# A change to a kernel

A Trainium2 kernel in raw Bass. Each change is traced through the code before it is run; then its result is given, and at the end why.

## The inputs

From the reference program:

~~~python
D_MODEL = 1024
BATCH = 1
SEQ = 1024
DEPTH = 1
DEC_BATCH = 8
DEC_SEQ = 4
PAST_LEN = 8192
PAGE_SIZE = 128
MIX_WIDTH = D_MODEL
POOL_WIDTH = MIX_WIDTH // 2
CONV_WIDTH = MIX_WIDTH - POOL_WIDTH
POOL_WINDOWS = (2, 4, 8, 16)
N_POOL_GROUPS = len(POOL_WINDOWS)
POOL_GROUP = POOL_WIDTH // N_POOL_GROUPS
POOL_STATE = max(POOL_WINDOWS) - 1
CONV_KERNEL = 31
CONV_STATE = CONV_KERNEL - 1
N_IN = POOL_WIDTH + 2 * CONV_WIDTH
PEER_HEADS = 8
PEER_KEY_DIM = 256
PEER_HALF = PEER_KEY_DIM // 2
N_KEYS = 128
N_EXPERTS = N_KEYS * N_KEYS
PEER_TOPK = 16
PEER_BLOCK = 128
N_MOD = 6
EPS = 1e-6
kernel_name = 'hybrid_pool_conformer_peer_adaln_step'
_drawn_inputs = setup_inputs
def setup_inputs(seed: int = 0) -> dict:
    key = jax.random.key(seed)
    ks = jax.random.split(key, 24)
    f32 = jnp.float32
    nrm = lambda k, shp, s: (jax.random.normal(k, shp, f32) * s).astype(f32)
    D = D_MODEL
    return {
        'x_prompt': nrm(ks[0], (BATCH, SEQ, D), 1.0),
        'x_sample': nrm(ks[1], (DEC_BATCH, DEC_SEQ, D), 1.0),
        'state_pool': nrm(ks[2], (DEPTH, DEC_BATCH, POOL_STATE, POOL_WIDTH), 1.0),
        'state_conv': nrm(ks[3], (DEPTH, DEC_BATCH, CONV_STATE, CONV_WIDTH), 0.5),
        'c_prompt': nrm(ks[4], (BATCH, D), 1.0),
        'c_sample': nrm(ks[5], (DEC_BATCH, D), 1.0),
        'w_ada': nrm(ks[6], (DEPTH, D, N_MOD * D), 0.5 * D ** -0.5),
        'b_ada': nrm(ks[7], (DEPTH, N_MOD * D), 0.02),
        'g_norm1': 1.0 + nrm(ks[8], (DEPTH, D), 0.05),
        'g_norm2': 1.0 + nrm(ks[9], (DEPTH, D), 0.05),
        'w_in': nrm(ks[10], (DEPTH, D, N_IN), D ** -0.5),
        'b_in': nrm(ks[11], (DEPTH, N_IN), 0.02),
        'w_pool': nrm(ks[12], (DEPTH, N_POOL_GROUPS, POOL_GROUP, POOL_GROUP), POOL_GROUP ** -0.5),
        'pool_scale': 1.0 + nrm(ks[13], (DEPTH, POOL_WIDTH), 0.1),
        'conv_w': nrm(ks[14], (DEPTH, CONV_KERNEL, 1, CONV_WIDTH), CONV_KERNEL ** -0.5),
        'conv_b': nrm(ks[15], (DEPTH, CONV_WIDTH), 0.02),
        'ln_g': 1.0 + nrm(ks[16], (DEPTH, CONV_WIDTH), 0.05),
        'ln_b': nrm(ks[17], (DEPTH, CONV_WIDTH), 0.02),
        'w_out': nrm(ks[18], (DEPTH, MIX_WIDTH, D), MIX_WIDTH ** -0.5),
        'b_out': nrm(ks[19], (DEPTH, D), 0.02),
        'w_query': nrm(ks[20], (DEPTH, D, PEER_HEADS * PEER_KEY_DIM), D ** -0.5),
        'sub_keys': nrm(ks[21], (DEPTH, PEER_HEADS, 2, N_KEYS, PEER_HALF), PEER_HALF ** -0.5),
        'u_table': nrm(ks[22], (DEPTH, N_EXPERTS, D), D ** -0.5),
        'v_table': nrm(ks[23], (DEPTH, N_EXPERTS, D), PEER_HEADS ** -0.5),
        'g_final': 1.0 + nrm(jax.random.fold_in(key, 99), (D,), 0.05),
    }
def setup_inputs(seed=0):
    import zlib
    import numpy as np
    out = dict(_drawn_inputs(seed))
    spreads = {}
    factors = {'g_norm2': 4.178,
     'b_in': 2.816,
     'pool_scale': 2.735,
     'conv_b': 8.0,
     'ln_g': 6.482,
     'ln_b': 21.447,
     'b_out': 6.887}
    for name, (base, spread) in spreads.items():
        noise = np.random.default_rng([zlib.crc32(name.encode()), seed]).standard_normal(out[name].shape)
        drawn = base * np.exp(spread * noise) if base else spread * noise
        out[name] = __import__('jax').numpy.asarray(drawn.astype(out[name].dtype))
    for name, factor in factors.items():
        out[name] = (out[name] * factor).astype(out[name].dtype)
    return out
~~~

## The kernel

This version passes the check below. Parts that the changes do not touch are left out, as marked.

~~~python
from contextlib import ExitStack
import concourse.bass as bass
from concourse import mybir
F32 = mybir.dt.float32
U32 = mybir.dt.uint32
ALU = mybir.AluOpType
ACT = mybir.ActivationFunctionType
AX = mybir.AxisListType.X
P = 128
D = 1024
KC = D // P
T = 1024
NB = T // P
NS = 8
TS = 4
S = NS * TS
NT = T + S
# ... lines 18 to 29 left out
CH = 4
NCH = P // CH
LAG = NCH // 2
V_LAG = LAG + 1
NSG = S // 4
PARTS = 4
PK = H * K // PARTS
# ... lines 37 to 41 left out
LAST = NB - 1
IN_PSUM = 6
MORE = 6
U_LATE, V_LATE = 756, 720
SB = NB
# ... lines 47 to 74 left out
def rows(b):
    return P if b < NB else S
SCORES = [(0, 0), (1, 0), (2, 0), (0, 1), (1, 1), (2, 1), (3, 0), (3, 1)]
# ... lines 78 to 102 left out
def mixer_steps(g):
# ... lines 104 to 113 left out
    for n, bl in enumerate(PASSES[g]):
# ... lines 115 to 117 left out
        for b in bl:
            if b != SB:
                out += [("gap", 1), ("norm", b)]
        out += [("gap", 2)] + [("turn2", b) for b in bl if b != SB]
        if SB in bl:
            out += [("gap", 3), ("norm", SB), ("gap", 2), ("turn2", SB)]
# ... lines 124 to 126 left out
def lay_out():
    slots = [[] for _ in range((NB + 1) * NCH)]
    load = [0] * len(slots)
    scored = {}
    def cost(i):
        if i[0] in COST_BLOCK:
            return COST_BLOCK[i[0]] * sum(rows(b) for b in GROUPS[i[1]]) / P
        return COST.get(i[0], 0) / (2 if i[0] == "q" and i[2] == SB else 1)
    def fill(items, at, room):
        last = at
        for i in items:
# ... lines 138 to 142 left out
            while load[at] >= (9 if at < LAG else room):
                if LAG <= at < NCH:
                    load[at + 1] += load[at] - room
                at += 1
            slots[at].append(i)
            load[at] += cost(i)
            last = at
            if i[0] == "s":
                scored["last"], scored[i[1:]] = at, at + 1
                for h in range(2):
                    slots[at + h].append(("best", *i[1:], h))
        return at
    def spread(items, s0, s1):
        n = sum(1 for i in items if i[0] == "top")
        at, last = float(s0), s0
        for i in items:
# ... lines 159 to 164 left out
            if i[0] == "turn" and (last - V_LAG) % LAG > LAG - 5:
                last = at = last + LAG - (last - V_LAG) % LAG
            slots[last].append(i)
            if i[0] == "top":
                step, left = max(s1 - at, 1) / n, PIECES - 1 - i[3]
                if i[1] == 0 and left:
                    step = min(step, max(NCH * i[2] - 4 - at, 0) / left) if i[2] else step
# ... lines 172 to 177 left out
    for g in range(1, NG):
        steps = mixer_steps(g) + [("gap", 1)] + query_steps(g)
        if SB in GROUPS[g]:
# ... lines 181 to 184 left out
    last = 0
    for b in range(1, NB + 1):
        last = spread(top_steps([(part, b) for part in range(PARTS)]), max(last, 24 + 30 * (b - 1)), min(24 + 30 * b, NB * NCH - 3))
    return slots
def build(nc, x_prompt, x_sample, state_pool, state_conv, c_prompt, c_sample, w_ada, b_ada, g_norm1, g_norm2,
# ... lines 190 to 196 stand in the diff
            return ctx.enter_context(nc.sbuf_tensor(name, shape, dt))
        def sem(name):
            return ctx.enter_context(nc.semaphore(name))
        banks = [ctx.enter_context(nc.psum_tensor(f"bank{i}", [P, D], F32)) for i in range(4)]
        ps = [b[:, h * HALF:(h + 1) * HALF] for b in banks for h in range(2)]
        acc = [ps[0:2] for b in range(NB)] + [ps[4:6]]
        h2_bank = {b: banks[1 + i % 2] for i, b in enumerate(range(IN_PSUM, NB + 1))}
# ... lines 204 to 219 left out
        gt1 = sb("gt1", [P, D])
        mod2 = sb("mod2", [P, 4, D])
        S2, A2, GT2 = range(3)
        gfin = mod2[:, 3]
# ... lines 224 to 227 left out
        bout = hbuf[0:1, KC * MAXN - D:KC * MAXN]
        mixt = sb("mixt", [P, 2 * G, MAXN])
        h2t = [hbuf[:, i * D:(i + 1) * D].rearrange("p (k t) -> p k t", k=KC) for i in range(3)]
        h2t.append(hbuf[:, 3 * D:3 * D + KC * S].rearrange("p (k t) -> p k t", k=KC))
# ... lines 232 to 236 left out
        BS0, BS1 = 3 * (BX + MAXP), 3 * (BX + MAXP) + G * NS * (BX + TS)
        box_as = hbuf[:, BS0:BS1].rearrange("p (g b n) -> p g b n", g=G, b=NS)
        box_bs = hbuf[:, BS1:BS1 + 3 * NS * (BX + TS)].rearrange("p (g b n) -> p g b n", g=3, b=NS)
        zc = sb("zc", [P, G, CS + MAXP])
        zp = sb("zp", [P, G, PS + MAXP])
        zcs = sb("zcs", [P, G, NS, CS + TS])
        zps = sb("zps", [P, G, NS, PS + TS])
        dring = sb("dring", [P, 8, P])
        xr = sb("xr", [P, 2, D])
        sst = sb("sst", [P, 2, 4])
        nst = sb("nst", [P, 2, 4])
        u_ring = sb("u_ring", [P, NU, D])
# ... lines 249 to 254 stand in the diff
        s_mem = sb("s_mem", [P, 4, 4, NKEY])
        tops = sb("tops", [P, PARTS, 2, 4 * K])
        work = sb("work", [P, 2 * K * K])
        comb, comb_rep, s_rep = work[:, 0:K * K], work[:, K * K:2 * K * K], work[:, K * K:K * K + NKEY]
# ... lines 259 to 287 left out
        more += [m.rearrange("p a (b n) -> p (a b) n", n=HALF) for m in (h2[:, :, :], mod2[:, GT2:GT2 + 2, :])]
# ... lines 289 to 292 left out
        csil, prow, cwrow = h2[0:NR, 1, :], h2[0:36, 0, 0:P], h2[0:CK * G, 0, P:2 * P]
        sprow, scrow = xr[0:NS * PS, 1, 0:GW], xr[0:NS * CS // 2, 0, :].rearrange("p (h n) -> p h n", h=2)
# ... lines 295 to 315 left out
                return batch_no(g, 0, 0)
            return batch_no(g, (last - 8) // CK, (last - 8) % CK // 4) + 1
        c_in, par_in, wp_in, key_in, bada_in, g2_in, gfin_in = (
            sem(n) for n in ("c_in", "par_in", "wp_in", "key_in", "bada_in", "g2_in", "gfin_in"))
# ... lines 320 to 333 stand in the diff
        mod_ps, mod_taken, modt_ps, modt_ready, row_ps, row_taken = (
            sem(n) for n in ("mod_ps", "mod_taken", "modt_ps", "modt_ready", "row_ps", "row_taken"))
        bada_zero, x_zero = sem("bada_zero"), sem("x_zero")
        xss, xstd, xn_ready, xt_ps, xt_taken, xs_ready = (
            sem(n) for n in ("xss", "xstd", "xn_ready", "xt_ps", "xt_taken", "xs_ready"))
        proj_ps, sig_ready, glu_done, hp_ready = (sem(n) for n in ("proj_ps", "sig_ready", "glu_done", "hp_ready"))
        diag_ready, diag_used, conv_taken, box_ready, pool_ps, pool_taken, head_ready = (
            sem(n) for n in ("diag_ready", "diag_used", "conv_taken", "box_ready", "pool_ps", "pool_taken", "head_ready"))
        mean_ps, xc_ready, sq_ready, var_ps, lnstd_ready, yn_ready, cm_ready = (
            sem(n) for n in ("mean_ps", "xc_ready", "sq_ready", "var_ps", "lnstd_ready", "yn_ready", "cm_ready"))
        zs_ps, zs_ready, new_ready, st_ps, st_ready = (sem(n) for n in ("zs_ps", "zs_ready", "new_ready", "st_ps", "st_ready"))
        mix_ps, x1_ready, ss_done, std_done, h2_ready, h2_ps, h2t_ready = (
            sem(n) for n in ("mix_ps", "x1_ready", "ss_done", "std_done", "h2_ready", "h2_ps", "h2t_ready"))
        out_used, q_used, q_ps, qt_ready, s_ps, s_taken, s_used, top_ready, exp_ready, found = (
            sem(n) for n in ("out_used", "q_used", "q_ps", "qt_ready", "s_ps", "s_taken", "s_used", "top_ready", "exp_ready", "found"))
        h2_up = sem("h2_up")
        eidt_ps, eidt_ready, fold_ready, s0_used = sem("eidt_ps"), sem("eidt_ready"), sem("fold_ready"), sem("s0_used")
        u_free, v_free, gel_ready, act_ready, act_ps, act_taken, x_ready, acc_free, fin_ss, fin_std, y_ready = (
            sem(n) for n in ("u_free", "v_free", "gel_ready", "act_ready", "act_ps", "act_taken", "x_ready", "acc_free", "fin_ss", "fin_std", "y_ready"))
# ... lines 353 to 355 left out
        turned = [sum(1 for s_ in range(V_LAG + LAG * i) for step in steps[s_] if step[0] == "turn") for i in range(2 * NB)]
        turned.append(2 * NB + 1)
        def halves(s):
            return min(max((s - V_LAG) // LAG + 1, 0), 2 * NB)
        def v_chunk(s):
            return divmod(s - V_LAG, NCH) if 0 <= s - V_LAG < NB * NCH else None
        def s_at(part, b):
            return s_two[:, SCORE_NO[part, b] % 2] if b > 1 else s_mem[:, part] if b else s0[:, part]
        TOP_MEM = {2: 4, 3: 0, 4: 1, 5: 2, 6: 3, 7: 4, SB: 0}
        def best(part, b):
            if b < 2:
                return sv[:, :, :], si[:, :, :]
# ... lines 368 to 373 stand in the diff
            i = GROUPS[GROUP_OF[b]].index(b)
            return i * P, rows(b)
        def h2_cols(b):
            return h2t[3] if b == SB else h2t[GROUPS[GROUP_OF[b]].index(b)]
# ... lines 378 to 383 left out
        def all_cols(g):
            return sum(rows(b) for b in GROUPS[g])
# ... lines 386 to 398 left out
        for bs in GROUPS:
            XUSE += ([("state", 0), ("state", 1)] if SB in bs else []) + [("x", b) for b in bs] + [("x1", b) for b in bs]
        XNO = {use: i for i, use in enumerate(XUSE)}
        transfers = [[] for _ in range((NB + 1) * NCH)]
        for s_, todo in enumerate(steps):
            for step in todo:
                kind = step[0]
                if kind == "state":
                    transfers[s_] += [("xr", XNO["state", i] + 2) for i in range(2)]
                elif kind == "x":
                    transfers[s_].append(("xr", XNO["x", step[1]] + 2))
                elif kind == "in" and step[2:] == (2, 1, G - 1):
                    transfers[s_].append(("bout", step[1]))
                elif kind == "add":
                    transfers[s_ + 1].append(("x1", step[1]))
# ... lines 414 to 420 stand in the diff
                    transfers[s_ + 1].append(("xr", XNO["x1", step[1]] + 2))
                elif kind == "state_out":
                    transfers[s_ + 1].append(("state", step[1]))
        transfers[12].append(("mod",))
# ... lines 425 to 435 left out
        V_LAST, U_ALL = LAST * P + CH * (LAG + NSG + 1), NB * P + NSG * CH
# ... lines 437 to 439 left out
        u_spots = [u_ring[:, i] for i in range(NU)] + [wide[:, i * D:(i + 1) * D] for i in range(4)] + [tall[:, i * D:(i + 1) * D] for i in range(2)]
        v_spots = [v_ring[:, i] for i in range(NV)] + [flat_keys[:, i * D:(i + 1) * D] for i in range(2)]
        v_spots += [xr[:, 0], xr[:, 1], gt1[:, :], tall[:, 2 * D:3 * D]]
# ... lines 443 to 461 left out
        def mod_row(eng, out, n, r, count, ready):
            src = mod_dram[2 * n:2 * n + 2].rearrange("n (j q) c -> q n j c", q=S)[r]
            eng.dma_start(out.rearrange("p (n j c) -> p n j c", n=2, j=4), src.unsqueeze(0).broadcast_to([count, 2, 4, P])).then_inc(ready, 16)
# ... lines 465 to 470 left out
        def row_half(n):
            out = {2: gt1, 3: mod2[:, S2], 4: mod2[:, A2], 5: mod2[:, GT2]}[n // 2]
# ... lines 473 to 475 left out
        def _(sp):
# ... lines 477 to 480 left out
            def xr_load(i):
                use, b = XUSE[i]
                if i >= 2:
                    was, a = XUSE[i - 2]
                    if was == "state":
                        sp.wait_ge(zs_ps, 1)
                    elif was == "x":
# ... lines 488 to 497 stand in the diff
                                     state_conv[0].rearrange("(h b) s n -> (b s) h n", h=2)).then_inc(xr_in[i % 2], 16)
                    else:
                        sp.dma_start(xr[0:NS * PS, i % 2, 0:GW], state_pool[0].rearrange("b s n -> (b s) n")).then_inc(xr_in[i % 2], 16)
                else:
                    src = x_prompt[0, b * P:(b + 1) * P, :] if b < NB else x_sample.rearrange("b t d -> (b t) d")
                    sp.dma_start(xr[0:rows(b), i % 2], src).then_inc(xr_in[i % 2], 16)
            def bout_load(g):
                sp.wait_ge(proj_ps, projected_at(g, 2, G - 1))
                sp.dma_start(bout, b_out).then_inc(bout_in, 16)
            def x1_store(b):
                sp.wait_ge(x1_ready, b + 1)
# ... lines 509 to 531 stand in the diff
                for i in range(2):
                    sp.wait_ge(mod_stored[i], 16 * 3)
                for r in range(NS):
                    mod_row(sp, gt1[r * TS:(r + 1) * TS, :], 2, 1 + r, TS, gt1s_in)
            def sample_mod2():
                sp.wait_ge(h2_ready, NB)
                for r in range(NS):
                    for a, n in ((S2, 3), (A2, 4)):
                        mod_row(sp, mod2[r * TS:(r + 1) * TS, a], n, 1 + r, TS, mod2s_in)
            def state_store(s):
                sp.wait_ge(st_ready, s + 1)
# ... lines 543 to 546 left out
                else:
                    for b in range(NS):
                        if s == 2:
                            sp.dma_start(pool_sample[0, b, PS - TS:PS, :], st_out[b * TS:(b + 1) * TS, 2]).then_inc(st_stored, 16)
                        else:
                            sp.dma_start(conv_sample[0, b, CS - TS:CS, :], st_out[b * TS:(b + 1) * TS, 3]).then_inc(st_stored, 16)
            def last_modulations():
# ... lines 554 to 556 left out
                sp.dma_start(gfin, g_final.rearrange("(a d) -> a d", a=1).broadcast_to([P, D])).then_inc(gfin_in, 16)
                sp.wait_ge(mod_last, 16 * 2)
                sp.wait_ge(row_ps, 8)
                y_load(0)
# ... lines 561 to 570 left out
            for row, n_rows, src in ((0, 12, b_in), (12, 4, conv_b), (16, 4, ln_g), (20, 4, ln_b), (24, 4, pool_scale), (28, 8, g_norm1)):
                sp.dma_start(prow[row:row + n_rows, :], src[0].rearrange("(c p) -> c p", p=P)).then_inc(par_in, 16)
# ... lines 573 to 595 left out
            sp.dma_start(pool_sample[0, :, 0:PS - TS, :], state_pool[0, :, TS:PS, :]).then_inc(st_stored, 16)
            sp.dma_start(conv_sample[0, :, 0:CS - TS, :], state_conv[0, :, TS:CS, :]).then_inc(st_stored, 16)
            for s, todo in enumerate(transfers):
                for t in todo:
                    if t[0] == "xr":
                        xr_load(t[1])
                    elif t[0] == "bout":
                        bout_load(t[1])
# ... lines 604 to 610 stand in the diff
                        sample_gt1()
                    elif t[0] == "mod2":
                        sample_mod2()
# ... lines 614 to 633 stand in the diff
        def _(pool):
            pool.memset(bada[:, :, :], 0.0)
            pool.memset(g2q[:, :, :], 0.0)
            pool.drain().then_inc(bada_zero, 1)
# ... lines 638 to 659 left out
            def first_boxes():
                pool.wait_ge(hp_ready, G)
                a, b, z, n = box_a, box_b, zp, BX + prompt_cols(0)
                pool.tensor_tensor(a[:, :, 0:n], z[:, :, 1:n + 1], z[:, :, 0:n], ALU.add)
                pool.drain()
                pool.tensor_tensor(b[:, :, 2:n], a[:, 1:4, 2:n], a[:, 1:4, 0:n - 2], ALU.add)
                pool.drain()
                pool.tensor_tensor(a[:, 2:4, 6:n], b[:, 1:3, 6:n], b[:, 1:3, 2:n - 4], ALU.add)
                pool.drain()
                pool.tensor_tensor(b[:, 2:3, 14:n], a[:, 3:4, 14:n], a[:, 3:4, 6:n - 8], ALU.add)
                pool.drain()
                for w, k in ((box_a, 0), (box_b, 1)):
                    m = w[:, 0:3:2, BX:BX + 16]
                    last = pool.tensor_tensor(m, m, inv[:, k:k + 3:2, :], ALU.mult)
# ... lines 674 to 680 left out
            def u_fetch(b, k):
# ... lines 682 to 687 left out
                if n == U_LATE:
                    pool.wait_ge(q_ps, len(SCORES))
                if n >= U_LATE + NU:
                    pool.wait_ge(u_free, n - NU - MORE + 1)
                elif NU <= n < U_LATE:
                    pool.wait_ge(u_free, n - NU + 1)
# ... lines 694 to 697 left out
            def v_fetch(b, i):
# ... lines 699 to 704 left out
                if n == 4:
                    pool.wait_ge(s0_used, 1)
                if n == V_LATE:
                    pool.wait_ge(s_ps, len(SCORES))
# ... lines 709 to 715 stand in the diff
                    pool.wait_ge(v_free, n - NV - NU - 2 * MORE + 1)
                elif n >= V_LATE + NV:
                    pool.wait_ge(v_free, n - NV - MORE + 1)
                elif NV <= n < V_LATE:
# ... lines 720 to 725 left out
            for p in range(NB + 1):
                for c in range(NCH):
# ... lines 728 to 730 left out
                    if v_chunk(p * NCH + c):
                        b, vc = v_chunk(p * NCH + c)
# ... lines 733 to 737 left out
        def _(act):
            act.wait_ge(c_in, 32)
            act.activation(csil, csil, ACT.Silu).then_inc(csil_ready, 1)
            def diagonals(g, c, q):
# ... lines 742 to 746 left out
                for j in range(4 * q, min(4 * q + 4, CK)):
                    last = act.activation(diag_at(g, c, j), ident[:, :], ACT.Copy, scale=cw[:, j, c:c + 1])
                last.then_inc(diag_ready, 1)
            def x_root(b):
                act.wait_ge(xss, b + 1)
                n = rows(b)
                act.activation(sst[0:n, b % 2, 1:2], sst[0:n, b % 2, 0:1], ACT.Sqrt, bias=eps_c[0:n, :], scale=1.0 / D).then_inc(xstd, 1)
            def x_columns(b):
# ... lines 755 to 760 left out
                if b == SB:
                    last = act.activation(h1t[:, :, t0:t0 + S], ps[pair(b)[0]][:, 0:KC * S].rearrange("p (k t) -> p k t", k=KC), ACT.Copy)
                last.then_inc(xt_taken, 1)
            def projected(g, m, c):
# ... lines 765 to 770 left out
                else:
# ... lines 772 to 774 left out
                    if all_cols(g) > np:
                        last = act.activation(zps[:, c, :, PS:PS + TS], bank[:, np:np + S].rearrange("p (b t) -> p b t", b=NS),
# ... lines 777 to 785 left out
            def pooled(g, c):
                act.wait_ge(pool_ps, g * G + c + 1)
                np = prompt_cols(g)
                last = act.activation(mixt[:, c, 0:np], ps[4 + c % 2][:, 0:np], ACT.Copy, scale=psc[:, c:c + 1])
                if all_cols(g) > np:
                    last = act.activation(mixt[:, c, np:np + S], ps[7][:, P + c * S:P + (c + 1) * S], ACT.Copy, scale=psc[:, c:c + 1])
# ... lines 792 to 804 left out
            def row_take(n):
                act.wait_ge(row_ps, n - 3)
                act.activation(row_half(n), ps[ROW_BANK[n]][:, :], ACT.Copy).then_inc(row_taken, 1)
            def h2_root(b):
                act.wait_ge(ss_done, b + 1)
                n = rows(b)
                act.activation(nst[0:n, b % 2, 1:2], nst[0:n, b % 2, 0:1], ACT.Sqrt, bias=eps_c[0:n, :], scale=1.0 / D).then_inc(std_done, 1)
            def h2_columns(b):
                act.wait_ge(h2_ps, b + 1)
                for h in range(2 if b < NB else 0):
                    last = act.activation(h2_cols(b)[:, 4 * h:4 * h + 4, :], ps[pair(b)[h]][:, :].rearrange("p (a t) -> p a t", a=4), ACT.Copy)
                if b == SB:
                    last = act.activation(h2_cols(b), ps[pair(b)[0]][:, 0:KC * S].rearrange("p (k t) -> p k t", k=KC), ACT.Copy)
                last.then_inc(h2t_ready, 1)
            def query(part, b):
                i, n = SCORE_NO[part, b], rows(b)
# ... lines 821 to 823 left out
                act.activation(qt[:, i % 2, :, 0:n], q_bank(b)[:, 0:4 * n].rearrange("p (a t) -> p a t", a=4), ACT.Copy).then_inc(qt_ready, 1)
            def take_scores(part, b):
# ... lines 826 to 828 left out
                act.activation(s_at(part, b), ps[7][:, :].rearrange("p (a m) -> p a m", a=4), ACT.Copy).then_inc(s_taken, 1)
# ... lines 830 to 833 left out
            def state_rows(s):
                act.wait_ge(st_ps, s + 1)
                n = (PS, CS, S, S)[s]
                act.activation(st_out[0:n, s], ps[2 + s % 2][0:n, :], ACT.Copy).then_inc(st_ready, 1)
            def gelu(b, part):
                act.wait_ge(u_free, b * P + (part + 1) * PK)
                g = dot[:, b % 2, part * PK:(part + 1) * PK]
                act.activation(g, g, ACT.Gelu).then_inc(gel_ready, 1)
            def take_weights(b, h):
# ... lines 843 to 846 left out
                act.activation(actt[:, :], ps[6][:, P:2 * P], ACT.Copy).then_inc(act_taken, 1)
            def spread(b, i):
# ... lines 849 to 855 left out
                if b < NB:
                    src = actt[:, :].rearrange("p (j a q) -> p j a q", j=4, a=2)[:, :, :, 8 * (i % 2):8 * (i % 2) + 8]
                    act.activation(spots[0:HK2, :, :, 0], src[0:HK2, :, 0], ACT.Copy)
                    act.activation(spots[HK2:P, :, :, 16], src[HK2:P, :, 1], ACT.Copy).then_inc(x_ready, 1)
                else:
# ... lines 861 to 870 stand in the diff
                act.activation(st[:, 3:4], st[:, 2:3], ACT.Sqrt, bias=eps_c[:, :], scale=1.0 / D).then_inc(fin_std, 1)
            def next_tile(*used):
                i = tile_after(*used)
                if i is not None:
                    act.wait_ge(*tile_used(BEFORE[i]))
                    act.dma_start(places[PLACE[i]], tile_source(i)).then_inc(w_at[PLACE[i]], 16)
            def keys(i):
                act.wait_ge(key_ps, i + 1)
                act.activation(keyt[:, 4 * i:4 * i + 4, :], ps[7 - i % 2][:, :].rearrange("p (a m) -> p a m", a=4), ACT.Copy).then_inc(key_ready, 1)
# ... lines 880 to 889 left out
            for m in (0, 2):
# ... lines 891 to 895 left out
                if m == 0:
# ... lines 897 to 900 left out
                    for c, w in enumerate(WIN):
                        act.activation(wpw[:, c, :], wpn[:, c, :], ACT.Copy, scale=1.0 / w)
                    act.drain()
                    act.activation(wpn[:, :, :], wpn[:, :, :], ACT.Copy, scale=-1.0).then_inc(wp_ready, 1)
# ... lines 905 to 926 left out
            for part, b in SCORES[:2 * PARTS]:
# ... lines 928 to 932 left out
            for p in range(NB + 1):
                for c in range(NCH):
                    if v_chunk(p * NCH + c):
                        b, vc = v_chunk(p * NCH + c)
# ... lines 937 to 944 left out
                    if p == 0 and c == LAG - 3:
                        act.wait_ge(mod_taken, 12)
                        act.activation(xflat, act_w[:, 0:1].broadcast_to([P, 2 * 4 * XW]), ACT.Copy)
# ... lines 948 to 951 left out
                    if c == V_LAG and p:
# ... lines 953 to 957 left out
                    for step in steps[p * NCH + c]:
# ... lines 959 to 996 left out
                                query(part, b)
                        elif kind == "s":
                            take_scores(*step[1:])
                        elif kind == "exp":
# ... lines 1001 to 1007 stand in the diff
        def _(dve):
            def modulation(n):
                dve.wait_ge(mod_ps, 2 * n + 2)
# ... lines 1011 to 1017 left out
                last = dve.tensor_tensor(m, ps[n % 2][:, 0:P], bada[:, n], ALU.add)
                if n in (8, 9):
                    dve.drain()
                    last = dve.scalar_tensor_tensor(out=m, in0=m, scalar=1.0, in1=g2q[:, n - 8], op0=ALU.add, op1=ALU.mult)
                last.then_inc(mod_taken, 1)
            def norm_x(b):
                n = rows(b)
                x, s = xr_at("x", b)[0:n], sst[0:n, b % 2]
                xr_wait(dve, "x", b)
                dve.tensor_tensor_reduce(scratch[0:n, :], x, x, 1.0, 0.0, ALU.mult, ALU.add, s[:, 0:1]).then_inc(xss, 1)
# ... lines 1028 to 1030 left out
                dve.tensor_scalar(x, x, s[:, 2:3], None, ALU.mult).then_inc(xn_ready, 1)
# ... lines 1032 to 1038 left out
            def sample_columns():
                t0, n = cols(SB)
                dve.wait_ge(xt_taken, SB + 1)
                shape = [P, KC, NS, TS]
                hs = h1t[:, :, t0:t0 + n].rearrange("p k (b t) -> p k b t", b=NS)
                dve.tensor_tensor(hs, hs, modt[:, 1, :, 1:NR].unsqueeze(3).broadcast_to(shape), ALU.mult)
                dve.drain()
                dve.tensor_tensor(hs, hs, modt[:, 0, :, 1:NR].unsqueeze(3).broadcast_to(shape), ALU.add).then_inc(xs_ready, 1)
            def states():
                dve.wait_ge(zs_ps, 1)
                for c in range(G):
                    n = NS * PS
# ... lines 1051 to 1054 left out
            def glu(g, c):
# ... lines 1056 to 1058 left out
                last = dve.scalar_tensor_tensor(out=zc[:, c, CS:CS + np], in0=bank[:, 0:np], scalar=bi[:, 4 + c:5 + c],
                                                in1=mixt[:, G + c, 0:np], op0=ALU.add, op1=ALU.mult)
                if SB in GROUPS[g]:
                    last = dve.scalar_tensor_tensor(out=zcs[:, c, :, CS:CS + TS], in0=bank[:, np:np + S].rearrange("p (b t) -> p b t", b=NS),
                                                    scalar=bi[:, 4 + c:5 + c],
                                                    in1=mixt[:, G + c, np:np + S].rearrange("p (b t) -> p b t", b=NS),
                                                    op0=ALU.add, op1=ALU.mult)
                last.then_inc(glu_done, 1)
            def boxes(g):
                dve.wait_ge(hp_ready, g * G + G)
                todo = [(box_a, box_b, zp, BX + prompt_cols(g))]
                if SB in GROUPS[g]:
                    todo.append((box_as, box_bs, zps, BX + TS))
                for a, b, z, n in todo:
                    dve.tensor_tensor(a[..., 0:n], z[..., 1:n + 1], z[..., 0:n], ALU.add)
                    dve.drain()
                    dve.tensor_tensor(b[..., 2:n], a[:, 1:4, ..., 2:n], a[:, 1:4, ..., 0:n - 2], ALU.add)
                    dve.drain()
                    dve.tensor_tensor(a[:, 2:4, ..., 6:n], b[:, 1:3, ..., 6:n], b[:, 1:3, ..., 2:n - 4], ALU.add)
                    dve.drain()
                    last = dve.tensor_tensor(b[:, 2:3, ..., 14:n], a[:, 3:4, ..., 14:n], a[:, 3:4, ..., 6:n - 8], ALU.add)
                last.then_inc(box_ready, 1)
            def taps(c0, c1):
                np = prompt_cols(0)
                for j in range(CK):
                    for c in range(c0, c1):
                        m, z, w = mixt[:, G + c, 0:np], zc[:, c, j:j + np], cw[:, j, c:c + 1]
                        if j == 0:
                            dve.tensor_scalar(m, z, w, cb[:, c:c + 1], ALU.mult, ALU.add)
                        else:
                            last = dve.scalar_tensor_tensor(out=m, in0=z, scalar=w, in1=m, op0=ALU.mult, op1=ALU.add)
# ... lines 1090 to 1101 left out
            def scale(g):
# ... lines 1103 to 1107 left out
                dve.tensor_tensor(m, m, rs[:, 0:n].unsqueeze(1).broadcast_to([P, G, n]), ALU.mult).then_inc(yn_ready, 1)
            def add_x(b):
                n = rows(b)
# ... lines 1111 to 1114 left out
                else:
                    dve.wait_ge(gt1s_in, 16 * NS)
                xr_wait(dve, "x1", b)
                for h in range(2):
                    dve.tensor_tensor(scratch[0:n, h * HALF:(h + 1) * HALF], ps[pair(b)[h]][0:n, :], gt1[0:n, h * HALF:(h + 1) * HALF], ALU.mult)
                dve.drain()
                dve.tensor_tensor(x, x, scratch[0:n, :], ALU.add).then_inc(x1_ready, 1)
                dve.drain()
                dve.tensor_tensor_reduce(scratch[0:n, :], x, x, 1.0, 0.0, ALU.mult, ALU.add, nst[0:n, b % 2, 0:1]).then_inc(ss_done, 1)
                dve.drain()
            def norm(b):
                n = rows(b)
                x, h = xr_at("x1", b)[0:n], norm_tile(b)
                if b < NB:
                    dve.wait_ge(row_taken, 6)
                else:
                    dve.wait_ge(mod2s_in, 16 * NS * 2)
# ... lines 1132 to 1138 stand in the diff
                dve.drain()
                dve.tensor_tensor(h, h, mod2[0:n, S2], ALU.add).then_inc(h2_ready, 1)
                dve.drain()
            def top16(vals, idx, src, rep):
# ... lines 1143 to 1160 left out
            def pair_top(part, b, j):
                vals = best(part, b)[0]
                dve.tensor_tensor(comb.rearrange("p (a b) -> p a b", a=K), vals[:, 2 * j].unsqueeze(2).broadcast_to([P, K, K]),
                                  vals[:, 2 * j + 1].unsqueeze(1).broadcast_to([P, K, K]), ALU.add)
                dve.drain()
                top16(fv[:, j], fpos[:, j], comb, comb_rep)
            def key_numbers(a):
# ... lines 1168 to 1171 left out
                dve.tensor_tensor(hot[:, :, :, :], hot[:, :, :, :], sif[:, a:4:2, :].unsqueeze(2).broadcast_to(shape), ALU.mult)
                dve.drain()
                dve.tensor_reduce(keyno[:, a], hot[:, :, :, :], AX, ALU.add)
                dve.drain()
            def piece(part, b, i):
                g = gate[:, b % RING, 2 * part:2 * part + 2, :]
                where = slice(part * PK, (part + 1) * PK)
# ... lines 1179 to 1201 left out
                else:
                    key_numbers(1)
                    e = eidf[:, b % 3, where]
                    dve.scalar_tensor_tensor(out=e.rearrange("p (a k) -> p a k", a=2),
                                             in0=keyno[:, 0], scalar=float(NKEY), in1=keyno[:, 1], op0=ALU.mult, op1=ALU.add)
                    dve.drain()
                    dve.tensor_copy(eid[:, b % RING, where], e)
                    dve.drain().then_inc(found, 1)
            def normalise(part, b):
                g = gate[:, b % RING, 2 * part:2 * part + 2, :]
                dve.wait_ge(exp_ready, TOP_NO[part, b] + 1)
                dve.tensor_reduce(fsum[:, 0:2], g, AX, ALU.add)
# ... lines 1214 to 1216 left out
                dve.tensor_tensor(g, g, fsum[:, 0:2].unsqueeze(2).broadcast_to([P, 2, K]), ALU.mult)
# ... lines 1218 to 1227 left out
                    dve.tensor_copy(eidt[:, b % RING, 0:S], ps[6][:, 0:S]).then_inc(eidt_ready, 1)
            def new_states():
                dve.wait_ge(q_ps, len(SCORES))
                for a, (z, n) in enumerate(((zps, PS), (zcs, CS))):
# ... lines 1232 to 1249 stand in the diff
                if b < NB:
                    dve.wait_ge(gel_ready, PARTS * b + 2 * h + 2)
                    if b:
                        dve.wait_ge(act_ps, 2 * b + h - 1)
                    where = slice(h * HK2, (h + 1) * HK2)
                    dve.tensor_tensor(act_w[:, where], dot[:, b % 2, where],
                                      gate[:, b % RING, h * H // 2:(h + 1) * H // 2].rearrange("p h k -> p (h k)"), ALU.mult)
                else:
# ... lines 1258 to 1261 left out
                    for q in range(4):
                        part, where = slice(q * S, (q + 1) * S), slice(q * PK, (q + 1) * PK)
                        dve.tensor_tensor(act_w[part, where], dot[part, b % 2, 0:PK],
                                          gate[part, b % RING, 2 * q:2 * q + 2, :].rearrange("p h k -> p (h k)"), ALU.mult)
                dve.drain().then_inc(act_ready, 1)
            def finish(b):
                dve.wait_ge(v_free, P * (b + 1) if b < NB else P * NB + S)
                dve.wait_ge(gfin_in, 16)
                if b < NB:
                    dve.wait_ge(row_taken, 8)
                else:
                    dve.wait_ge(gt2_in, 16 * TS)
# ... lines 1274 to 1287 stand in the diff
            dve.wait_ge(bada_in, 16 * 4)
            modulation(0)
            norm_x(0)
            modulation(1)
# ... lines 1292 to 1301 left out
            dve.scalar_tensor_tensor(out=modt[:, 1], in0=m[:, KC:2 * KC, 0:NR], scalar=1.0, in1=g1t.unsqueeze(2).broadcast_to([P, KC, NR]),
                                     op0=ALU.add, op1=ALU.mult).then_inc(modt_ready, 1)
# ... lines 1304 to 1318 left out
            for p in range(NB + 1):
                for c in range(NCH):
                    if p < NB or c < NSG:
                        chunk(p, c)
                    slot = p * NCH + c - DVE_LAG
                    for step in steps[slot] if slot >= 0 else []:
# ... lines 1325 to 1332 left out
                        elif kind == "x" and step[1] == SB:
# ... lines 1334 to 1342 left out
                        elif kind == "add":
# ... lines 1344 to 1351 left out
                            normalise(*step[1:])
                        elif kind == "turned":
                            transposed_numbers(*step[1:])
                        elif kind == "state_out" and step[1] == 0:
# ... lines 1356 to 1361 stand in the diff
                        weigh(p, 0)
                    if p and c == V_LAG:
                        finish(p - 1)
                    if p == NB and c == NSG:
                        weigh(NB, 0)
                    if p == LAST and c == NCH - 1:
                        for q in range(4):
                            dve.tensor_copy(eids[q * S:(q + 1) * S, :], eid[q * S:(q + 1) * S, SB % RING, q * PK:(q + 1) * PK])
# ... lines 1370 to 1372 left out
        def _(pe):
# ... lines 1374 to 1410 left out
            def x_turned(b):
                pe.wait_ge(xn_ready, b + 1)
                n = rows(b)
                if SB in GROUPS[GROUP_OF[b]]:
# ... lines 1415 to 1421 left out
            def project(g, m, h, c):
# ... lines 1423 to 1426 left out
                elif m == 0 and c == 0:
                    pe.wait_ge(xt_taken, GROUPS[g][-1] + 1)
                    if SB in GROUPS[g]:
# ... lines 1430 to 1487 left out
            def mix(b, p, i, h):
# ... lines 1489 to 1492 left out
                if first and b == GROUPS[g][0]:
                    if g:
                        pe.wait_ge(bout_in, 16 * g)
# ... lines 1496 to 1509 left out
            def h2_turned(b):
                pe.wait_ge(h2_ready, b + 1)
# ... lines 1512 to 1516 left out
                last.then_inc(h2_ps, 1)
            def query(part, b, h):
# ... lines 1519 to 1522 left out
                elif h == 0 and part:
                    pe.wait_ge(qt_ready, SCORE_NO[part - 1, b] + 1)
# ... lines 1525 to 1532 left out
            def scores(part, b):
                i = SCORE_NO[part, b]
                pe.wait_ge(qt_ready, i + 1)
# ... lines 1536 to 1568 left out
            def states_out(s):
# ... lines 1570 to 1572 left out
                if s >= 2:
                    pe.wait_ge(st_ready, s - 1)
# ... lines 1575 to 1718 left out
def kernel(**inputs):
# ... lines 1720 to 1725 left out
    for name in _INS:
        a = _np.ascontiguousarray(inputs[name])
        arrays[f"in_{name}_dram"] = a
        args.append(nc.dram_tensor(f"in_{name}_dram", a.shape, _mybir.dt.from_np(a.dtype), kind="ExternalInput").ap())
    for i, shape in enumerate(_OUTS):
        args.append(nc.dram_tensor(f"out_{i}_dram", shape, _mybir.dt.float32, kind="ExternalOutput").ap())
# ... lines 1732 to 1734 left out
~~~

## The check

Each version is built for the chip and then run in the instruction-level simulator with its race detector on. The run must end, and the outputs must be finite and agree with the reference within bounds. A version can fail by a data race, a semaphore race, a deadlock, NaN or inf, wrong values, a read of memory that it has not written, or a refusal by the build. The simulator fills memory that was never written with NaN and refuses most reads of bytes that still belong to an earlier tile.

## Change 1, to the kernel above

~~~diff
--- before.py
+++ after.py
@@ -190,7 +190,7 @@
           w_in, b_in, w_pool, pool_scale, conv_w, conv_b, ln_g, ln_b, w_out, b_out, w_query, sub_keys,
           u_table, v_table, g_final, y_prompt, y_sample, pool_prompt, conv_prompt, pool_sample, conv_sample):
     x1_dram = nc.dram_tensor("x1_scratch", [NT, D], F32, kind="Internal").ap()
-    h2_dram = nc.dram_tensor("h2_scratch", [NB + 1, P, D], F32, kind="Internal").ap()
+    h2_dram = nc.dram_tensor("h2_scratch", [S, D], F32, kind="Internal").ap()
     mod_dram = nc.dram_tensor("mod_scratch", [12, P, P], F32, kind="Internal").ap()
     with ExitStack() as ctx:
         def sb(name, shape, dt=F32):
@@ -249,6 +249,7 @@
         v_ring = sb("v_ring", [P, NV, D])
         h2 = sb("h2", [P, 2, D])
         y = sb("y", [P, D])
+        root = sb("root", [P, NB])
         scratch = sb("scratch", [P, D])
         st = sb("st", [P, 6])
         qt = sb("qt", [P, 2, 4, P])
@@ -320,14 +321,15 @@
         w_at = [sem(f"w_at{i}") for i in range(len(places))]
         xr_in = [sem(f"xr_in{i}") for i in range(2)]
         bout0_in = sem("bout0_in")
-        bout_in, gt1s_in, mod2s_in, gt2_in, h2_in, y_in = (
-            sem(n) for n in ("bout_in", "gt1s_in", "mod2s_in", "gt2_in", "h2_in", "y_in"))
+        bout_in, gt1s_in, mod2s_in, gt2_in, h2_in, mod2p_in = (
+            sem(n) for n in ("bout_in", "gt1s_in", "mod2s_in", "gt2_in", "h2_in", "mod2p_in"))
+        y_in = [sem(f"y_in{i}") for i in range(2)]
         u_in = [sem(f"u_in{i}") for i in range(NU + MORE)]
         v_in = [sem(f"v_in{i}") for i in range(NV + MORE)]
         mod_stored = [sem(f"mod_stored{i}") for i in range(2)]
         mod_last = sem("mod_last")
         x1_stored = [sem(f"x1_stored{i}") for i in range(2)]
-        h2_stored = [sem(f"h2_stored{i}") for i in range(2)]
+        h2_stored = sem("h2_stored")
         st_stored, y_stored = sem("st_stored"), sem("y_stored")
         const_ready, csil_ready, ct_ps, ct_ready, par_ps, par_ready, key_ps, key_ready, wp_ready = (
             sem(n) for n in ("const_ready", "csil_ready", "ct_ps", "ct_ready", "par_ps", "par_ready", "key_ps", "key_ready", "wp_ready"))
@@ -368,6 +370,8 @@
             q = TOP_MEM[b]
             m = tops[:, part] if q == 4 else s_mem[:, q].rearrange("p a m -> p (a m)").rearrange("p (r v k) -> p r v k", r=PARTS, v=2)[:, part]
             return m[:, 0].rearrange("p (a k) -> p a k", a=4), m[:, 1].bitcast(U32).rearrange("p (a k) -> p a k", a=4)
+        def y_at(b):
+            return y[:, :] if b == 0 or b % 2 else h2[:, 0]
         def norm_tile(b):
             return h2[:, b] if b < 2 else xr_at("x1", b)[0:rows(b)]
         def cols(b):
@@ -414,7 +418,8 @@
                     if step[1] == LAST:
                         transfers[s_ + 1].append(("gt1",))
                 elif kind == "norm":
-                    transfers[s_ + 2].append(("h2", step[1]))
+                    if step[1] == SB:
+                        transfers[s_ + 2].append(("h2",))
                     if step[1] == LAST:
                         transfers[s_ + 2].append(("mod2",))
                 elif kind == "turn2" and step[1] < LAST:
@@ -488,10 +493,7 @@
                         sp.wait_ge(xt_ps, a + 1)
                     else:
                         sp.wait_ge(h2_ps, a + 1)
-                        if a < 2:
-                            sp.wait_ge(x1_stored[a % 2], 16)
-                        else:
-                            sp.wait_ge(h2_stored[a % 2], 16 * (a // 2))
+                        sp.wait_ge(x1_stored[a % 2], 16 * (a // 2 + 1))
                 if use == "state":
                     if b == 0:
                         sp.dma_start(xr[0:NS * CS // 2, i % 2, :].rearrange("p (h n) -> p h n", h=2),
@@ -509,23 +511,28 @@
                 if b >= 2:
                     sp.wait_ge(x1_stored[b % 2], 16 * (b // 2))
                 sp.dma_start(x1_dram[b * P:b * P + rows(b), :], xr_at("x1", b)[0:rows(b)]).then_inc(x1_stored[b % 2], 16)
-            def h2_store(b):
-                sp.wait_ge(h2_ready, b + 1)
-                if b >= 4:
-                    sp.wait_ge(h2_stored[b % 2], 16 * (b // 2 - 1))
-                sp.dma_start(h2_dram[b, 0:rows(b)], norm_tile(b)).then_inc(h2_stored[b % 2], 16)
-            def h2_load(p):
-                sp.wait_ge(h2_stored[p % 2], 16 * (p // 2))
-                sp.wait_ge(u_free, P * (p - 1))
-                for q in range(P // rows(p)):
-                    n = rows(p)
-                    sp.dma_start(h2[q * n:(q + 1) * n, p % 2], h2_dram[p, 0:n]).then_inc(h2_in, 16)
+            def h2_store():
+                sp.wait_ge(h2_ready, NB + 1)
+                sp.dma_start(h2_dram[0:S], norm_tile(SB)).then_inc(h2_stored, 16)
+                for a, n in ((S2, 3), (A2, 4)):
+                    mod_row(sp, mod2[0:S, a], n, 0, S, mod2p_in)
+            def h2_load():
+                sp.wait_ge(h2_stored, 16)
+                sp.wait_ge(u_free, P * IN_PSUM)
+                for q in range(TS):
+                    sp.dma_start(h2[q * S:(q + 1) * S, 1], h2_dram[0:S]).then_inc(h2_in, 16)
             def y_load(b):
                 sp.wait_ge(x1_stored[b % 2], 16 * (b // 2 + 1))
-                sp.dma_start(y[:, :], x1_dram[b * P:(b + 1) * P, :]).then_inc(y_in, 16)
+                if b == 2:
+                    sp.wait_ge(u_free, P)
+                sp.dma_start(y_at(b), x1_dram[b * P:(b + 1) * P, :]).then_inc(y_in[b % 2], 16)
+            def sample_y():
+                sp.wait_ge(x1_stored[SB % 2], 16 * (SB // 2 + 1))
+                for j in range(TS):
+                    sp.dma_start(y_at(SB)[j * S:j * S + NS, :], x1_dram[T:NT, :].rearrange("(r j) d -> j r d", j=TS)[j]).then_inc(y_in[SB % 2], 16)
             def y_store(b):
                 sp.wait_ge(y_ready, b + 1)
-                sp.dma_start(y_prompt[0, b * P:(b + 1) * P, :], y[:, :]).then_inc(y_stored, 16)
+                sp.dma_start(y_prompt[0, b * P:(b + 1) * P, :], y_at(b)).then_inc(y_stored, 16)
                 sp.wait_ge(y_stored, (b + 1) * 16)
             def sample_gt1():
                 sp.wait_ge(x1_ready, NB)
@@ -604,7 +611,7 @@
                     elif t[0] == "x1":
                         x1_store(t[1])
                     elif t[0] == "h2":
-                        h2_store(t[1])
+                        h2_store()
                     elif t[0] == "state":
                         state_store(t[1])
                     elif t[0] == "gt1":
@@ -614,20 +621,23 @@
                     elif t[0] == "mod":
                         last_modulations()
                 p = s // NCH
-                if s % NCH == NCH - 2 and 0 < p < NB:
-                    h2_load(p + 1)
                 if s % NCH == V_LAG + 3 and 0 < p < NB:
                     y_store(p - 1)
-                    y_load(p)
+                    if p == 1:
+                        y_load(1)
+                    if p < LAST:
+                        y_load(p + 1)
+                if s == LAST * NCH + V_LAG + 4:
+                    sample_y()
+                if s == LAST * NCH + V_LAG + 5:
+                    h2_load()
             y_store(LAST)
-            sp.wait_ge(x1_stored[SB % 2], 16 * (SB // 2 + 1))
             for j in range(TS):
-                sp.dma_start(y[j * S:j * S + NS, :], x1_dram[T:NT, :].rearrange("(r j) d -> j r d", j=TS)[j]).then_inc(y_in, 16)
                 sp.dma_start(mod2[j * S:j * S + NS, GT2].rearrange("p (n j c) -> p n j c", n=2, j=4),
                              mod_dram[10:12].rearrange("n (j q) c -> q n j c", q=S)[1:NR]).then_inc(gt2_in, 16)
             sp.wait_ge(y_ready, NB + 1)
             for j in range(TS):
-                sp.dma_start(y_sample[:, j, :], y[j * S:j * S + NS, :]).then_inc(y_stored, 16)
+                sp.dma_start(y_sample[:, j, :], y_at(SB)[j * S:j * S + NS, :]).then_inc(y_stored, 16)
             sp.wait_ge(y_stored, NB * 16 + TS * 16)
             sp.wait_ge(st_stored, 16 * (4 + 2 * NS))
         @block.gpsimd
@@ -709,7 +719,8 @@
                     pool.wait_ge(x1_ready, NB + 1)
                     for i in range(2):
                         pool.wait_ge(x1_stored[i], 16 * ((NB - i) // 2 + 1))
-                        pool.wait_ge(h2_stored[i], 16 * ((NB - i) // 2))
+                    pool.wait_ge(h2_stored, 16)
+                    pool.wait_ge(h2_ps, NB + 1)
                 if V_LAST + NV + MORE <= n < V_LAST + NV + NU + 2 * MORE:
                     pool.wait_ge(u_free, n - V_LAST - NV - MORE + 1 + U_ALL - NU - MORE)
                 elif n >= V_LAST + NV + NU + 2 * MORE:
@@ -861,10 +872,10 @@
                     act.activation(spots[HK2:P, :, :, 16], spots[HK2:P, :, :, 17], ACT.Copy)
                     act.activation(spots[:, :, :, 0], actt[:, 0:S].rearrange("p (r j) -> p j r", j=TS), ACT.Copy).then_inc(x_ready, 1)
             def h2_to_psum(b):
-                act.wait_ge(h2_in, 16 * (b - 1 if b < NB else NB - 2 + P // S))
+                act.wait_ge(h2_in, 16 * TS)
                 for h in range(2):
                     where = slice(h * HALF, (h + 1) * HALF)
-                    last = act.activation(h2_bank[b][:, where], h2[:, b % 2, where], ACT.Copy)
+                    last = act.activation(h2_bank[b][:, where], h2[:, 1, where], ACT.Copy)
                 last.then_inc(h2_up, 1)
             def fin_root(b):
                 act.wait_ge(fin_ss, b + 1)
@@ -1001,7 +1012,7 @@
                             softmax(*step[1:])
                         elif kind == "state_out":
                             state_rows(step[1])
-                    if c == NCH - 3 and IN_PSUM <= p + 1 <= NB:
+                    if c == NCH - 3 and p + 1 == NB:
                         h2_to_psum(p + 1)
             fin_root(NB)
         @block.vector
@@ -1132,7 +1143,7 @@
                 if b >= 2:
                     dve.wait_ge(x1_stored[b % 2], 16 * (b // 2 + 1))
                 dve.wait_ge(std_done, b + 1)
-                r = nst[0:n, b % 2, 2:3]
+                r = nst[0:n, b % 2, 2:3] if b == SB else root[:, b:b + 1]
                 dve.reciprocal(r, nst[0:n, b % 2, 1:2])
                 dve.drain()
                 dve.scalar_tensor_tensor(out=h, in0=x, scalar=r, in1=mod2[0:n, A2], op0=ALU.mult, op1=ALU.mult)
@@ -1232,18 +1243,27 @@
                     for c in range(G):
                         last = dve.tensor_copy(new_rows[:, a, c].rearrange("p (b t) -> p b t", b=NS), z[:, c, :, n:n + TS])
                 last.then_inc(new_ready, 1)
+            def h2_at(b):
+                return h2_bank[b][:, :] if b >= IN_PSUM else h2[:, 0 if b == 0 else 1]
+            def h2_again(b):
+                dve.wait_ge(y_in[b % 2], 16 * (b // 2 + 1))
+                if b > 4:
+                    dve.wait_ge(mod2p_in, 16 * 2)
+                dve.scalar_tensor_tensor(out=h2_at(b), in0=y_at(b), scalar=root[:, b:b + 1], in1=mod2[:, A2], op0=ALU.mult, op1=ALU.mult)
+                dve.drain()
+                dve.tensor_tensor(h2_at(b), h2_at(b), mod2[:, S2], ALU.add)
+                dve.drain()
             def chunk(b, c):
-                if c == 0:
-                    if b >= IN_PSUM:
-                        dve.wait_ge(h2_up, b - IN_PSUM + 1)
-                    elif b >= 2:
-                        dve.wait_ge(h2_in, 16 * (b - 1))
+                if c == 0 and 2 <= b < IN_PSUM:
+                    h2_again(b)
+                if c == 0 and b == SB:
+                    dve.wait_ge(h2_up, 1)
                 for j in range(CH):
                     k = c * CH + j
                     n = b * P + k
                     row, landed, times = u_place(n)
                     dve.wait_ge(landed, 16 * (times + 1))
-                    dve.tensor_tensor_reduce(row, row, h2[:, b % 2] if b < IN_PSUM else h2_bank[b][:, :], 1.0, 0.0, ALU.mult, ALU.add,
+                    dve.tensor_tensor_reduce(row, row, h2_at(b), 1.0, 0.0, ALU.mult, ALU.add,
                                              dot[:, b % 2, k:k + 1]).then_inc(u_free, 1)
                 dve.drain()
             def weigh(b, h):
@@ -1274,14 +1294,15 @@
                 for i in range(2):
                     dve.tensor_tensor(scratch[:, i * HALF:(i + 1) * HALF], acc[b][i][:, :], mod2[:, GT2, i * HALF:(i + 1) * HALF], ALU.mult)
                 dve.drain().then_inc(acc_free, 1)
-                dve.wait_ge(y_in, 16 * (b + 1 if b < NB else NB + TS))
-                dve.tensor_tensor(y[:, :], y[:, :], scratch[:, :], ALU.add)
-                dve.drain()
-                dve.tensor_tensor_reduce(scratch[:, :], y[:, :], y[:, :], 1.0, 0.0, ALU.mult, ALU.add, st[:, 2:3]).then_inc(fin_ss, 1)
+                dve.wait_ge(y_in[b % 2], 16 * (b // 2 + 1 if b < NB else NB // 2 + TS))
+                o = y_at(b)
+                dve.tensor_tensor(o, o, scratch[:, :], ALU.add)
+                dve.drain()
+                dve.tensor_tensor_reduce(scratch[:, :], o, o, 1.0, 0.0, ALU.mult, ALU.add, st[:, 2:3]).then_inc(fin_ss, 1)
                 dve.wait_ge(fin_std, b + 1)
                 dve.reciprocal(st[:, 5:6], st[:, 3:4])
                 dve.drain()
-                dve.scalar_tensor_tensor(out=y[:, :], in0=y[:, :], scalar=st[:, 5:6], in1=gfin, op0=ALU.mult, op1=ALU.mult).then_inc(y_ready, 1)
+                dve.scalar_tensor_tensor(out=o, in0=o, scalar=st[:, 5:6], in1=gfin, op0=ALU.mult, op1=ALU.mult).then_inc(y_ready, 1)
                 dve.drain()
             dve.wait_ge(ct_ps, 1)
             dve.tensor_copy(ct[:, :, 0:NR], ps[7][:, 0:KC * NR].rearrange("p (k r) -> p k r", k=KC)).then_inc(ct_ready, 1)
@@ -1356,6 +1377,8 @@
                             new_states()
                     if p == 0 and c in (8, 9):
                         modulation(2 + c)
+                    if c == NCH - 4 and IN_PSUM <= p + 1 < NB:
+                        h2_again(p + 1)
                     if p and c == 0:
                         weigh(p - 1, 1)
                     if p < NB and c == LAG:
~~~

### Trace

1. Hunks in order.
- `h2_dram` shrinks to [S, D].
- A new `root` [P, NB] is added.
- `y_in` becomes two semaphores, `mod2p_in` is new, `h2_stored` becomes one.
- `y_at` picks `y` or `h2[:, 0]`.
- The "h2" transfer remains for SB only.
- The `xr_load` wait becomes `x1_stored`.
- `h2_store`, `h2_load`, `y_load`, `sample_y` and `y_store` are rewritten, and the SP loop is rescheduled.
- Pool waits `h2_stored` and `h2_ps` before late V rows.
- ACT's `h2_to_psum` serves only block 8.
- `norm` keeps its reciprocal in `root`.
- DVE gains `h2_again`, `h2_at` and a call at `c == NCH - 4`; `finish` uses `y_at`.

2. Places. NCH=32, LAG=16, V_LAG=17. `y_at`: blocks 0,1,3,5,7 in `y`; 2,4,6,8 in `h2[:, 0]`. `h2_at`: 0 in `h2[:, 0]`; 1 to 5 in `h2[:, 1]`; 6 in banks[1], 7 in banks[2], 8 in banks[1]. `root` adds 32 bytes per partition.

3. Does a load into `y` or `h2[:, 0]` overwrite live data? Slot 52: `y_store(0)` waits `y_ready` 1 and its own completion, then `y_load(1)` fills `y`. `y_load(2)` waits `u_free` 128, the last read of `h2[:, 0]` by block 0. Slot 84: `y_store(1)`, then `y_load(3)` into `y`. Slot 116: `y_store(2)`, then `y_load(4)` into `h2[:, 0]`. Slot 212: `y_store(5)`, `y_load(7)`. Slot 244: `y_store(6)`; slot 245 loads sample rows into `h2[:, 0]`. Each of these loads but `y_load(2)` follows the completed store of the previous owner.

4. Counts. `y_in[0]` gets blocks 0,2,4,6, so 64, then four sample loads, so 128; `finish(8)` waits 16*(4+4)=128. `y_in[1]` reaches 64 and `finish(7)` waits 64. Block 2: `h2_again(2)` waits 32. Two loads on one semaphore are never both in flight, because each is behind a `y_store` whose `y_ready` followed the earlier wait. The Trainium skill's DMA page warns of exactly that sharing; here it does not arise.

5. Does `y_load(p + 1)` hang SP, its `x1_store` being queued later? Slot 52 needs block 2's store issued by then; slot 148 needs block 5's. `spread` aims part 0 of block b before slot `NCH * i[2] - 4`: 60 for block 2, 156 for block 5. Queries follow the whole mixer of their group (`mixer_steps(g) + [("gap", 1)] + query_steps(g)`), and "add" precedes "norm" by the data flow. That puts the add of block 2 at about 50 or earlier and of block 5 well before 148. Exact slots hang on left-out lines. The margin for block 2 is the thin one.

6. `h2_again` operands. `scalar_tensor_tensor` reads `y_at(b)`, `root[:, b:b + 1]` and `mod2[:, A2]`, all SBUF; out may be PSUM, fp32. The second op reads one PSUM input and one from SBUF, which the Trainium skill's PSUM page allows (at most one tensor input from PSUM). Drains separate them. `root` column b is written by `norm(b)` for prompt blocks, all 128 rows. The value matches the old h2: x1 times reciprocal times A2 plus S2. It reads x1 back from DRAM, and neither tile is altered before `finish`.

7. Is `mod2` still prompt data? `sample_mod2` overwrites partitions 0 to 31 of S2 and A2 after `h2_ready` 8; `h2_store` restores row 0 after `h2_ready` 9, two increments of 16, and `b > 4` waits 32. Row 0 is the prompt row, since samples use `1 + r`. `n` 3 and 4 match the S2 and A2 mapping, and A2's stored row already holds (1+a)*g2.
Blocks 2 to 4 have no such wait. They are safe when `norm(7)` comes after slot 128 on DVE, since `sample_mod2` waits on its increment. Working back from step 5, block 5's first score lies near or before 150, and between `norm(7)` and it stand gap 2, turn2, gap 3, norm SB, gap 2, turn2 and the query. That places `norm(7)` roughly in the 130s. The precise slot is in left-out lines; the choice of `b > 4` fits it.

8. Can block 5's wait deadlock? `h2_again(5)` runs at slot 160 and needs `norm(SB)` earlier on DVE. Part 0's queries for block 5 come after SB's turn2 and before 156, so `norm(SB)` is earlier. The SP transfer two slots later is at worst behind slot 148's `y_store(3)`, which needs only `finish(3)` at slot 145. No cycle shows.

9. PSUM ownership. `h2_again(6)` writes banks[1] at slot 188, where ACT wrote at slot 189. Earlier ACT reads of banks[1] (`state_rows` uses `ps[2 + s % 2]`, perhaps `pair` or `q_bank`) were on the same engine as the write; now DVE must be behind them. DVE has waited on `gel_ready` from ACT and, through `y_in[0]` at 64, on SP up to slot 180. A `q` or state step at slots 181 to 188 in these banks would be open, but the placement and `q_bank` are left out. `h2_again(7)` writes banks[2] at slot 220 while block 6 reads banks[1]. ACT's write for block 8 at slot 253 follows its `gelu(6, …)` waits up to `u_free` 896, so block 6's reads of banks[1] are over.

10. `h2_load` writes `h2[:, 1]` after `u_free` 768, the last read by block 5; block 7 is in PSUM. Four loads give 64 = 16*TS, covering all 128 partitions. ACT waits that, and DVE waits `h2_up` 1.

11. Removed waits. `xr_load` keeps `h2_ps` a+1 and now waits `x1_stored[a % 2]` at 16*(a//2+1), right for a=0 (16) and a=7 (64). The dropped h2 store no longer reads `xr`. Pool's late V rows wait `h2_stored` 16, `h2_ps` 9 and both `x1_stored`, so every reader of `xr` is covered.

12. Sample finish: partitions of `h2[:, 0]` outside the 8 per group hold block 6's output, finite and never stored. `gt2_in` loads still follow `y_store(LAST)`.

13. Forecast: no printed line shows a fault. The riskiest new access is the prompt read of `mod2` by `h2_again`, closed for block 5 on by `dve.wait_ge(mod2p_in, 16 * 2)` and for 2 to 4 by `norm(7)` following slot 128. The remaining doubt is the one-slot-earlier DVE write of banks[1], a race if it fails. A pass is expected.

Verdict before the run: it passes the check (chance of passing: 71 in 100).

### Result

The version failed with a data race.

~~~text
PsumBankConflict: PSUM bank conflict (core 0): DVE WRITE(bank1) and the earlier Activation READ(bank1) both use PSUM bank 2, partitions 0-31, and nothing orders them: the earlier instruction is Activation instruction #697 and engine DVE is only synchronized with Activation instructions through #696.
Prior Instruction I-10141 : ACT Activation wait:S[st_ps]>=3 out=[dt.float32@hbuf_set+1024:[[3328, 32], [1, 512]]] in=[dt.float32@bank1_set:[[1024, 32], [1, 512]], 0, 1, 0] func=ActivationFunctionType.Copy  update:S[st_ready]++1
Current Instruction I-15341 : DVE TensorScalarPtr wait:S[mod2p_in]>=32 out=[dt.float32@bank1_set:[[1024, 128], [1, 1024]]] in=[dt.float32@h2_set:[[2048, 128], [1, 1024]], dt.float32@root_set+6:[[8, 128], [1, 1]], dt.float32@mod2_set+1024:[[4096, 128], [1, 1024]]] op0=AluOpType.mult reverse0=False op1=AluOpType.mult reverse1=False apply_transpose=False is_tensor_scalar_addr=False is_scalar_tensor_tensor=True is_tensor_tensor_scan=False negate_second_output=False 
~~~

## Trying a fix

Step 9 left this open: `h2_again(6)` writes banks[1] (I-15341) with no wait covering `state_rows(2)`, the `st_ps` 3 read of `ps[2]` (ACT #697). DVE must follow every earlier ACT access, so ACT signals `h2_up` where it once wrote; `h2_again(7)` and banks[2] likewise.

~~~diff
--- before.py
+++ after.py
@@ -1015,4 +1015,6 @@
                     if c == NCH - 3 and p + 1 == NB:
                         h2_to_psum(p + 1)
+                    elif c == NCH - 3 and IN_PSUM <= p + 1 < NB:
+                        act.drain().then_inc(h2_up, 1)
             fin_root(NB)
         @block.vector
@@ -1255,8 +1257,8 @@
                 dve.drain()
             def chunk(b, c):
-                if c == 0 and 2 <= b < IN_PSUM:
+                if c == 0 and b >= IN_PSUM:
+                    dve.wait_ge(h2_up, b - IN_PSUM + 1)
+                if c == 0 and 2 <= b < NB:
                     h2_again(b)
-                if c == 0 and b == SB:
-                    dve.wait_ge(h2_up, 1)
                 for j in range(CH):
                     k = c * CH + j
@@ -1378,6 +1380,4 @@
                     if p == 0 and c in (8, 9):
                         modulation(2 + c)
-                    if c == NCH - 4 and IN_PSUM <= p + 1 < NB:
-                        h2_again(p + 1)
                     if p and c == 0:
                         weigh(p - 1, 1)
~~~

The ACT drain covers both state-row reads and any query read before slots 189 and 221. DVE waits for counts 1, 2 and 3 at slots 192, 224 and 256, the points where the passing kernel waited, so no new wait cycle should arise. Rebuilding at chunk 0 matches blocks 2 to 5 and no buffer grows. The remaining risk is a later fault that this one hid, in the sample loads or the last V rows. Chance of passing: 85 in 100.

The patched version passed the check.

The run confirms the missing ACT-to-DVE order on banks[1]; the patched version was not run on a chip. The drained `h2_up` signal cures it, covering all of ACT's earlier compute, more than the state rows need. It gives up the early rebuild at slots 188 and 220. The wait for block 7 rests on a guess: no message showed an ACT access to banks[2], and no run tested that hunk alone.

## Why change 1 failed

The rule is that two engines must be kept apart per PSUM bank and quadrant, reads included, as the Trainium skill's PSUM page says. Before the change, `h2_to_psum(6)` wrote the bank from ACT, the engine of the state copies, after its `h2_in` wait; the DVE write has no wait that covers them.

On a chip, an overlap would raise the collision error and can corrupt the read, and a DVE write landing first would replace the state rows. Whether the timing gets there was not run.

The trace in hindsight. Step 9 saw that DVE must now be behind ACT's reads, then left the pair open because placement was left out, and step 13 still forecast a pass.

Printed code pointed to a late read. `new_states` waits `q_ps` at `len(SCORES)`, so the state copies that depend on it, likely the last two, come after the last query. Pool waits for the same count at `U_LATE` = 756, and 756 / 4 is slot 189, beside the DVE write at slot 188. No printed DVE wait names `st_ready`.

Step 4 is also loose: it says two loads on one semaphore are never in flight, yet `sample_y` puts four on `y_in[0]`. The wait for the full 128 makes that harmless. Step 7's "roughly in the 130s" for `norm(7)` was an estimate. Step 13 ranked the prompt read of `mod2` as riskiest; the patched version keeps that read and its wait, though blocks 6 and 7 now reach it at chunk 0.

To carry over. When a PSUM bank's write moves from one engine to another, list every earlier reader and writer of the bank, the old engine's own included, and find for each a wait on the new engine that covers it, directly or through another engine, or, for the new engine's own accesses, an explicit drain.
